# A change to a kernel

A Trainium2 kernel in Tile. Each change is traced through the code before it is run; then its result is given, and at the end why.

## The inputs

From the reference program:

~~~python
D_MODEL = 1024
BATCH = 1
SEQ = 512
DEPTH = 1
CHUNK = 64
N_META = 16
Q_BLOCK = 128
EPS = 1e-6
GLA_HEADS = 4
GLA_DK = 64
GLA_DV = 128
GLA_GATE_RANK = 16
GLA_TAU = 16.0
GLA_QK = GLA_HEADS * GLA_DK
GLA_VW = GLA_HEADS * GLA_DV
MLA_HEADS = 4
MLA_Q_RANK = 256
MLA_KV_RANK = 128
MLA_NOPE = 128
MLA_ROPE = 64
MLA_V = 128
MLA_OUT = MLA_HEADS * MLA_V
ROPE_BASE = 10000.0
D_MIX = GLA_VW + MLA_OUT
IN_WIDTHS = (GLA_QK, GLA_QK, GLA_VW, GLA_VW, GLA_GATE_RANK, MLA_Q_RANK, MLA_KV_RANK, MLA_ROPE)
D_IN = sum(IN_WIDTHS)
N_GROUPS = 8
EXPERTS_PER_GROUP = 8
N_EXPERTS = N_GROUPS * EXPERTS_PER_GROUP
TOP_K = 2
D_EXPERT = 512
MOE_BLOCK = 128
HG_HEADS = 8
HG_DK = 64
HG_DV = 64
HG_WIDTH = HG_HEADS * HG_DK
CONV_WIDTH = 512
CONV_K = 3
N_BRANCH = 2
PEER_HEADS = 8
PEER_NKEYS = 128
PEER_N = PEER_NKEYS * PEER_NKEYS
PEER_QDIM = 256
PEER_HALF = PEER_QDIM // 2
PEER_TOPK = 16
PEER_BLOCK = 128
IN_SPLITS = [HG_WIDTH] * 4 + [CONV_WIDTH] * 3 + [N_BRANCH * D_MODEL]
def setup_inputs(seed=0):
    out = dict(first_inputs(seed))
    for name, value in second_inputs(seed + 1).items():
        if name != "x":
            out[name + "_2"] = value
    return out
def setup_inputs(seed=0):
    import zlib
    import numpy as np
    out = dict(_drawn_inputs(seed))
    spreads = {}
    factors = {'mla_q_norm': 4.65,
     'mla_kv_norm': 3.791,
     'router_group_b': 11.61,
     'router_expert_b': 12.656,
     'hg_lb_logits_2': 4.142,
     'hg_out_norm_g_2': 12.171,
     'norm_final_g_2': 23.859,
     'gla_b_a': 3.236,
     'gla_out_norm': 6.238,
     'ffn_norm': 3.574,
     'norm_ffn_g_2': 10.805}
    for name, (base, spread) in spreads.items():
        noise = np.random.default_rng([zlib.crc32(name.encode()), seed]).standard_normal(out[name].shape)
        drawn = base * np.exp(spread * noise) if base else spread * noise
        out[name] = __import__('jax').numpy.asarray(drawn.astype(out[name].dtype))
    for name, factor in factors.items():
        out[name] = (out[name] * factor).astype(out[name].dtype)
    return out
~~~

## The kernel

This version passes the check below. Parts that the changes do not touch are left out, as marked.

~~~python
import math
from contextlib import ExitStack
import numpy as np
import concourse.bass as bass
import concourse.tile as tile
from concourse import mybir
from concourse._compat import with_exitstack
FT = mybir.dt.float32
FR = mybir.dt.float32r
BF = mybir.dt.bfloat16
F16 = mybir.dt.float16
I32 = mybir.dt.int32
U32 = mybir.dt.uint32
I8 = mybir.dt.int8
AF = mybir.ActivationFunctionType
OP = mybir.AluOpType
AX = mybir.AxisListType
PS = bass.MemoryType.PSUM
D = 1024
T = 512
NM = 16
L = T + NM
HL = L // 2
EPS = 1e-6
RING = 4
NEG = -1.0e30
_VECS = [("mix_norm", 8), ("gla_b_a", 2), ("gla_out_norm", 4), ("mla_q_norm", 2), ("mla_kv_norm", 1),
# ... lines 28 to 30 left out
VOFF = {}
# ... lines 32 to 35 left out
NV = _o
CONSTS = ["ident", "ones", "chunk_causal", "before", "blk4", "ones64"]
class K:
    pass
def _dbg(k, name, ap):
    if k.dbg is not None and name in k.dbg:
        k.nc.sync.dma_start(k.dbg[name], ap)
def split(k, pool, src, shape, tag, bufs, tags=None):
    nc = k.nc
    th, tl = tags or (tag + "h", tag + "l")
    hi = pool.tile(shape, FR, name=tag + "h", tag=th, bufs=bufs)
    lo = pool.tile(shape, FR, name=tag + "l", tag=tl, bufs=bufs)
    nc.scalar.activation(hi, src, AF.Copy)
    nc.vector.tensor_tensor(lo, src, hi.bitcast(FT), op=OP.subtract)
    return hi, lo
def mm3(k, outs, wh, wl, xh, xl, first=True, last=True):
    nc = k.nc
    kc = wh.shape[1]
    for c in range(kc):
        for n, (w, x) in enumerate(((wh, xh), (wh, xl), (wl, xh))):
            for o, s in outs:
                nc.tensor.matmul(o, w[:, c, :], x[:, c, s], start=first and c == 0 and n == 0,
                                 stop=last and c == kc - 1 and n == 2)
def phase_a(k):
    tc, nc, I = k.tc, k.nc, k.I
# ... lines 61 to 63 left out
    with ExitStack() as ctx:
        sb = ctx.enter_context(tc.tile_pool(name="a_sb", bufs=1, reuse_waits="tile"))
        wk = ctx.enter_context(tc.tile_pool(name="a_wk", bufs=2, reuse_waits="tile"))
        pools = ctx.enter_context(ExitStack())
        ps = pools.enter_context(tc.tile_pool(name="a_ps", bufs=2, reuse_waits="tile", space=PS))
        def pm(n=1, parts=128):
            if n == 1:
                t = ps.tile([128, 512], FT, name="mm", tag="mm", bufs=4)
            else:
                t = ps.tile([128, 2, 512], FT, name="uu", tag="uu", bufs=2)
            return t
        gain = lambda n, c: k.vecs[:, VOFF[n] + c:VOFF[n] + c + 1]
        xg = [sb.tile([128, 8, L], FR, name=f"xg{i}", tag="big", bufs=2) for i in range(2)]
        xh, xl = xg
        rstd = sb.tile([128, L], FT, name="rstd")
        pss = pm(2)
        rope = sb.tile([128, 2, L], FT, name="rope")
        nc.scalar.dma_start(rope, I["rope"])
        wa2 = sb.tile([80, 256], FT, name="wa2")
        nc.scalar.dma_start(wa2[64:80], I["w_a2"])
        rmask = sb.tile([128, L], FT, name="rmask")
# ... lines 85 to 87 left out
        mrow = sb.tile([1, 128], BF, name="mrow")
        nc.gpsimd.memset(mrow[:, 0:64], 1.0)
        nc.gpsimd.memset(mrow[:, 64:128], 0.0)
        nrow = sb.tile([1, 64], BF, name="nrow")
        nc.gpsimd.memset(nrow, NEG)
        for c in range(8):
# ... lines 94 to 97 left out
            sq = wk.tile([128, L], FT, name="sq", tag="t528", bufs=5)
# ... lines 99 to 104 left out
        rcol = sb.tile([128, 5], FT, name="rcol")
# ... lines 106 to 110 left out
        def wunit(w, c0, M, kc=8):
            return split(k, wk, w[:, :, c0:c0 + M], [128, kc, M], f"w{kc}", 2)
        def evac(dst, p, s=None):
            if s is None:
                nc.vector.tensor_tensor(dst.rearrange("p (a b) -> p a b", a=2), p[:dst.shape[0], :, :HL],
                                        r2[:dst.shape[0]], op=OP.mult)
            else:
                nc.vector.tensor_tensor(dst, p, rstd[:, s], op=OP.mult)
        def unit528(w, c0, M, dst):
            wh, wl = wunit(w, c0, M)
            p = pm(2)
            mm3(k, [(p[:M, i, :HL], s) for i, s in enumerate(halves)], wh, wl, xh, xl)
            evac(dst, p)
        def unit512(w, c0, dst):
            wh, wl = wunit(w, c0, 128)
            p = pm()
            mm3(k, [(p, X0)], wh, wl, xh, xl)
            evac(dst, p, X0)
        w = k.load(I["w_in0"], [128, 8, 208])
        X = sb.tile([80, L], FT, name="X")
        unit528(w, 128, 80, X)
        kv = sb.tile([128, L], FT, name="kv", tag="s2")
        unit528(w, 0, 128, kv)
        w = k.load(I["w_ink"], [128, 8, 256])
        kq = sb.tile([128, 4, L], FT, name="kq", tag="s10")
# ... lines 136 to 140 left out
        b = sb.tile([128, 2, L], FT, name="b", tag="s4")
        for c in range(2):
# ... lines 143 to 146 left out
            xa = wk.tile([128, L], FT, name="xa", tag="t528", bufs=5)
            e = wk.tile([128, L], FT, name="e", tag="t528", bufs=5)
            la = wk.tile([128, L], FT, name="la", tag="t528", bufs=5)
# ... lines 150 to 157 left out
        qz = sb.tile([128, 2, T], FT, name="qz")
# ... lines 159 to 164 left out
        dec = sb.tile([128, 2, 8], FT, name="dec")
        ke = sb.tile([128, 2, T], FT, name="ke")
        k2 = sb.tile([128, 2, L], FT, name="k2")
        for c in range(2):
            last = bx(c)[:, :, 63:64]
            nc.scalar.activation(dec[:, c], bx(c)[:, :, 63], AF.Exp, scale=1.0 / 16)
            eb = wk.tile([128, T], FT, name="eb", tag="t528", bufs=5)
            en = wk.tile([128, T], FT, name="en", tag="t528", bufs=5)
            el = wk.tile([128, L], FT, name="el", tag="t528", bufs=5)
# ... lines 174 to 184 left out
        vz = sb.tile([128, 5, 512], FT, name="vz")
# ... lines 186 to 197 left out
        def latent(z, n, cols, norm):
# ... lines 199 to 201 left out
            for c in range(kc):
                sq = wk.tile([128, L], FT, name="sq2", tag="t528", bufs=5)
# ... lines 204 to 206 left out
            rs = wk.tile([128, L], FT, name="rs", tag="t528", bufs=5)
# ... lines 208 to 213 left out
            hl = sb.tile([128, 2, kc, cols], FR, name=norm, tag="s5" if kc == 1 else "s8")
            hi, lo = hl[:, 0], hl[:, 1]
            for c in range(kc):
                y = wk.tile([128, L], FT, name="y", tag="t528", bufs=5)[:, :cols]
# ... lines 218 to 225 left out
        sr = sb.tile([128, 4, T], FT, name="sr")
# ... lines 227 to 233 left out
        qkn = sb.tile([128, 8, L], FT, name="qkn", tag="big", bufs=2)
# ... lines 235 to 240 left out
        vm = sb.tile([128, 5, 512], FT, name="vm", tag="s10")
# ... lines 242 to 249 left out
        qr = sb.tile([128, 2, T], FT, name="qr", tag="s4")
        for u in range(8):
# ... lines 252 to 260 left out
            else:
                t = wk.tile([128, T], FT, name="t", tag="t528", bufs=5)
                nc.vector.tensor_tensor(t, p, rope[:, 1, X0], op=OP.mult)
                nc.vector.tensor_tensor(qr[:, u - 6], qr[:, u - 6], t, op=OP.add)
        kr = sb.tile([128, L], FT, name="kr", tag="s2")
        t = wk.tile([128, L], FT, name="ts", tag="t528", bufs=5)
# ... lines 267 to 272 left out
        k2t = sb.tile([128, 5, 256], FT, name="k2t", tag="s5")
# ... lines 274 to 279 left out
        S = sb.tile([128, 2, 8, 128], FT, name="S", tag="s8")
# ... lines 281 to 294 left out
        Y = sb.tile([128, 8, T], FT, name="Y", tag="big", bufs=2)
        def gla(h):
# ... lines 297 to 302 left out
            att = wk.tile([128, 4, 128], FT, name="att", tag="t528", bufs=5)
# ... lines 304 to 313 left out
            sq = wk.tile([128, T], FT, name="sqo", tag="t528", bufs=5)
# ... lines 315 to 317 left out
            rs = wk.tile([128, T], FT, name="rso", tag="t528", bufs=5)
            nc.scalar.activation(rs, p2, AF.Sqrt, scale=1.0 / 128, bias=k.eps)
            nc.vector.reciprocal(rs, rs)
            y = wk.tile([128, T], FT, name="yo", tag="t528", bufs=5)
# ... lines 322 to 324 left out
        def mla_scores(h, j):
            a, c = h % 2, h // 2
            rows = slice(64 * a, 64 * a + 64)
            N = NM + 128 * (j + 1)
# ... lines 329 to 342 left out
            mx = wk.tile([128, 4], FT, name="mx", bufs=4)
            nc.vector.tensor_reduce(mx[:, 0:1], src, axis=AX.XY, op=OP.max, negate=True)
            nc.vector.tensor_scalar(mx[:, 1:2], mx[:, 0:1], scale, None, op0=OP.mult)
            P = wk.tile([128, L], FT, name="P", tag="P", bufs=3)
# ... lines 347 to 352 left out
        def mla_out(h, j, P, po):
# ... lines 354 to 358 left out
            PT = wk.tile([128, 5, 128], FT, name="PT", tag="PT", bufs=2)
# ... lines 360 to 366 left out
        for h in range(4):
            Ps = {0: mla_scores(h, 0)}
            gla(h)
            po = ps.tile([128, 512], FT, name="mm", tag="mm", bufs=4)
# ... lines 371 to 377 left out
        ps8 = ctx.enter_context(tc.tile_pool(name="a_ps8", bufs=1, reuse_waits="tile", space=PS))
        po = [ps8.tile([128, 512], FT, name=f"po{u}") for u in range(8)]
# ... lines 380 to 391 left out
def group_sums(k, p, c, sq, w=None):
    g = 32 * (c % 4)
    w = k.ones[:, 0:32] if w is None else w.to_broadcast([128, 32])
    k.nc.tensor.matmul(p[g:g + 32], w, sq, start=c < 4, stop=c >= 4, skip_group_check=True)
def group_cols(k, s, out):
    for j in range(T // 128):
        k.nc.tensor.matmul(out[:, j:j + 1], s[:, 128 * j:128 * j + 128], k.pick, start=True, stop=True)
def col_rsqrt(k, pool, v, tag):
    nc = k.nc
    tt, ts = nc.vector.tensor_tensor, nc.vector.tensor_scalar
    y, t = (pool.tile(list(v.shape), FT, name=f"{tag}{i}", bufs=1) for i in "yt")
    nc.scalar.activation(y, v, AF.Sqrt)
    nc.vector.reciprocal(y, y)
    tt(t, y, y, op=OP.mult)
    tt(t, t, v, op=OP.mult)
    ts(t, t, -0.5, 1.5, op0=OP.mult, op1=OP.add)
    tt(y, y, t, op=OP.mult)
    return y
def col_rows(k, p, y):
    for j in range(T // 128):
        k.nc.tensor.matmul(p[:, 128 * j:128 * j + 128], y[:, j:j + 1].to_broadcast([128, 128]), k.ident,
                           start=True, stop=True)
def token_rstd(k, wk, ps, x, n, out, tag="sq"):
    nc = k.nc
    p = ps()
    for c in range(len(x)):
        sq = wk.tile([128, T], FT, name="sq", tag=tag, bufs=3)
        nc.scalar.activation(sq, x[c], AF.Square)
        nc.tensor.matmul(p, k.ones, sq, start=c == 0, stop=c == len(x) - 1)
    nc.scalar.activation(out, p, AF.Sqrt, scale=1.0 / n, bias=k.eps)
    nc.vector.reciprocal(out, out)
def phase_b(k):
    tc, nc, I = k.tc, k.nc, k.I
    G, E = 16, 64
    gain = lambda n, c: k.vecs[:, VOFF[n] + c:VOFF[n] + c + 1]
    hx = k.hT[:, :, NM:]
    with ExitStack() as ctx:
        sb = ctx.enter_context(tc.tile_pool(name="b_sb", bufs=1, reuse_waits="tile"))
        wk = ctx.enter_context(tc.tile_pool(name="b_wk", bufs=2, reuse_waits="tile"))
        ps = ctx.enter_context(tc.tile_pool(name="b_ps", bufs=1, reuse_waits="tile", space=PS))
        k.ring2 = (ctx.enter_context(tc.tile_pool(name="b_ring", bufs=10, reuse_waits="tile")), 10)
        def pm(tag="m", bufs=2):
            return ps.tile([128, 512], FT, name="p" + tag, tag=tag, bufs=bufs)
        iof = sb.tile([128, 64], FT, name="iof")
        nc.gpsimd.iota(iof, pattern=[[1, 64]], base=0, channel_multiplier=0, allow_small_or_imprecise_dtypes=True)
        tid = sb.tile([128, 1], FT, name="tid")
        nc.gpsimd.iota(tid, pattern=[[1, 1]], base=1, channel_multiplier=1, allow_small_or_imprecise_dtypes=True)
        io1 = sb.tile([128, T], FT, name="io1")
        nc.gpsimd.iota(io1, pattern=[[1, T]], base=1, channel_multiplier=0, allow_small_or_imprecise_dtypes=True)
        onb = sb.tile([128, 128], BF, name="onb")
        nc.vector.tensor_copy(onb, k.ones)
        trb = sb.tile([128, 128], BF, name="trb")
        nc.vector.tensor_copy(trb, k.before)
        wr = sb.tile([128, 8, 72], FT, name="wr", tag="wr")
        nc.scalar.dma_start(wr, I["w_router"])
        rb = sb.tile([128, 72], FT, name="rb")
        nc.scalar.dma_start(rb, I["router_bias"])
        tt, ts, stt = nc.vector.tensor_tensor, nc.vector.tensor_scalar, nc.vector.scalar_tensor_tensor
        act = nc.scalar.activation
        gb = k.vecs[:, VOFF["ffn_norm"]:VOFF["ffn_norm"] + 8, None].to_broadcast([128, 8, 72])
        tt(wr, wr, gb, op=OP.mult)
        sums = pm("g", 1)
        lgp = [pm(tag) for tag in "xxoo"]
        for n, tag in enumerate(("xs", "xs", "yh", "yl")):
            sq = wk.tile([128, 2, T], FT, name="sq", tag=tag, bufs=1 + (tag == "xs"))
# ... lines 457 to 459 left out
        flat = lambda name, dt=FT: wk.tile([128, T], dt, name=name, tag="u", bufs=8)
# ... lines 461 to 464 left out
        v = sb.tile([128, 4], FT, name="v")
        ts(v, pt[:, 0:4], 1.0 / D, EPS, op0=OP.mult, op1=OP.add)
        rstd = col_rsqrt(k, sb, v, "rs")
        u3 = [sb.tile([128, 4, D], BF, name=f"u{n}") for n in range(3)]
        def rows(c4):
            for j in range(4):
                p = pm("m") if c4 or j < 2 else pm("r", 1)
                for c in range(4):
                    nc.tensor.transpose(p[:, 128 * c:128 * c + 128], hx[:, 4 * c4 + c, 128 * j:128 * j + 128], k.ident)
                a, b, c = (u[:, j, 512 * c4:512 * c4 + 512] for u in u3)
                r = flat("r")
                act(a, p, AF.Copy)
                tt(r, p, a, op=OP.subtract)
                act(b, r, AF.Copy)
                nc.gpsimd.tensor_tensor(c, r, b, op=OP.subtract)
# ... lines 480 to 483 left out
        lt = sb.tile([128, 4, 72], FT, name="lt", tag="wr")
# ... lines 485 to 488 left out
        sm = sb.tile([128, 24, 4], FT, name="sm")
        col = lambda i: sm[:, i]
        bc = lambda ap, n: ap[:, :, None].to_broadcast([128, 4, n])
        t8 = sb.tile([128, 4, 8], FT, name="t8")
# ... lines 493 to 495 left out
        tt(t8, gl, bc(col(0), 8), op=OP.is_equal)
        stt(t8, t8, -64.0, io8, op0=OP.mult, op1=OP.add)
        nc.vector.tensor_reduce(col(1), t8, axis=AX.X, op=OP.min)
        ts(col(1), col(1), 64.0, None, op0=OP.add)
        t9 = sb.tile([128, 4, 8], FT, name="t9")
        tt(t9, io8, bc(col(1), 8), op=OP.not_equal)
        ml = sb.tile([128, 4, 64], FT, name="ml")
        m8 = sb.tile([128, 4, 8], FT, name="m8")
        i8 = sb.tile([128, 4, 8], U32, name="i8")
# ... lines 505 to 509 left out
        e12 = sb.tile([128, 4, 2], FT, name="e12")
        nc.vector.tensor_copy(e12, i8[:, :, 0:2])
        o1 = sb.tile([128, 4, 64], FT, name="o1")
        o2 = sb.tile([128, 4, 64], FT, name="o2")
        tt(o1, io64, bc(e12[:, :, 0], 64), op=OP.is_equal)
        tt(o2, io64, bc(e12[:, :, 1], 64), op=OP.is_equal)
        mask = sb.tile([128, 4, 64], BF, name="mask")
        tt(mask, o1, o2, op=OP.add)
# ... lines 518 to 524 left out
        place = sb.tile([128, 4, 64], FT, name="place")
# ... lines 526 to 528 left out
        tt(t8, gl, bc(col(0), 8), op=OP.subtract)
# ... lines 530 to 534 left out
        ts(col(4), col(3), 1.0, None, op0=OP.add)
        nc.vector.reciprocal(col(4), col(4))
        tt(col(5), col(2), col(4), op=OP.mult)
        tt(col(6), col(5), col(3), op=OP.mult)
        tt(o1, o1, bc(col(5), 64), op=OP.mult)
        tt(o2, o2, bc(col(6), 64), op=OP.mult)
        tt(o1, o1, o2, op=OP.add)
        aux = sb.tile([128, 4, G, 17], BF, name="aux")
        rp = sb.tile([128, 3, 4], BF, name="rp")
        rest = sb.tile([128, 4], FT, name="rrest")
# ... lines 545 to 558 left out
        nr = sb.tile([128, 16], FT, name="nr")
        nri = sb.tile([1, 1], I32, name="nri")
# ... lines 561 to 565 left out
        def gather(g, place=place):
            sg = wk.tile([128, 4, 4, 32], BF, name="sg", bufs=2)
            for j in range(4):
                tt(sg[:, j], place[:, j, 4 * g:4 * g + 4, None].to_broadcast([128, 4, 32]), io32, op=OP.is_equal)
            xs = wk.tile([128, 8, 128], FT, name="xs", bufs=2)
            for c4 in range(2):
                p = pm("x", 2)
                for c in range(4):
                    o = slice(512 * c4 + 128 * c, 512 * c4 + 128 * c + 128)
                    for j in range(4):
                        for n, u in enumerate(u3):
                            nc.tensor.matmul(p[:, 128 * c:128 * c + 128], u[:, j, o], sg[:, j],
                                             start=j == 0 and n == 0, stop=j == 3 and n == 2)
                for c in range(4):
                    act(xs[:, 4 * c4 + c], p[:, 128 * c:128 * c + 128], AF.Copy, scale=gain("ffn_norm", 4 * c4 + c))
            pa = pm("m", 2)
            for j in range(4):
                nc.tensor.matmul(pa[:, 0:17], sg[:, j], aux[:, j, g], start=j == 0, stop=j == 3)
            ga = wk.tile([128, 4], FT, name="ga", bufs=2)
            t = wk.tile([128, 17], FT, name="gt", bufs=2)
            nc.vector.tensor_copy(t, pa[:, 0:17])
            t3 = t[:, 0:12].rearrange("p (a b) -> p a b", a=3)
            stt(t3, t3, 1.0, k.blk4[:, None, :].to_broadcast([128, 3, 4]), op0=OP.mult, op1=OP.mult,
                accum_out=ga[:, 0:1])
            tt(ga[:, 2:4], t[:, 12:15:2], t[:, 13:16:2], op=OP.add)
            tt(ga[:, 1:2], ga[:, 3:4], t[:, 16:17], op=OP.add)
            st = flat("st", FR)
            ts(st, io1, ga[:, 2:3], None, op0=OP.is_equal)
            return xs, ga, st
        def experts(g, nxt, after=None, which=None, early=()):
            xs, ga, st = nxt
            pg, pu = pm("g", 1), pm("r", 1)
            for p, n in ((pg, "expert_gate"), (pu, "expert_up")):
                for half in range(2):
                    ws, early = early or [k.load(I[n][4 * g + e, half], [128, 4, 512], which) for e in range(4)], ()
                    for c in range(4):
                        for e in range(4):
                            s = slice(32 * e, 32 * e + 32)
                            nc.tensor.matmul(p[s], xs[:, 4 * half + c, s], ws[e][:, c], start=half == 0 and c == 0,
                                             stop=half == 1 and c == 3, skip_group_check=True)
            hd = flat("hd")
            act(hd, pg, AF.Silu, scale=ga[:, 1:2])
            stt(hd, pu, ga[:, 1:2], hd, op0=OP.mult, op1=OP.mult)
            nxt = None if after is None else gather(after)
            p = pm("m", 2)
            for f in range(4):
                nc.tensor.transpose(p[:, 128 * f:128 * f + 128], hd[:, 128 * f:128 * f + 128], k.ident)
            ht = flat("ht").rearrange("p (a b) -> p a b", a=4)
            act(ht, p.rearrange("p (a b) -> p a b", a=4), AF.Copy)
            pd = [pm("x", 2) for _ in range(2)]
            for half in range(2):
                ws = [k.load(I["expert_down"][4 * g + e, half], [128, 2, 1024], which) for e in range(4)]
                for f in range(2):
                    for n in range(2):
                        for e in range(4):
                            s = slice(32 * e, 32 * e + 32)
                            nc.tensor.matmul(pd[n][s], ht[:, 2 * half + f, s], ws[e][:, f, 512 * n:512 * n + 512],
                                             start=half == 0 and f == 0, stop=half == 1 and f == 1,
                                             skip_group_check=True)
            yh = wk.tile([128, D], FR, name="yh", bufs=1)
            yl = wk.tile([128, D], FR, name="yl", bufs=1)
            for n in range(2):
                o = slice(512 * n, 512 * n + 512)
                nc.scalar.activation(yh[:, o], pd[n], AF.Copy, scale=ga[:, 0:1])
                stt(yl[:, o], pd[n], ga[:, 0:1], yh[:, o].bitcast(FT), op0=OP.mult, op1=OP.subtract)
            for c in range(8):
                p = pm("o", 2)
                nc.tensor.matmul(p, yh[:, 128 * c:128 * c + 128], st, start=True, stop=False)
                nc.tensor.matmul(p, yl[:, 128 * c:128 * c + 128], st, start=False, stop=True)
                tt(hx[:, c], hx[:, c], p, op=OP.add)
            return nxt
        nxt = gather(0)
        for g in range(G - 1):
            nxt = experts(g, nxt, g + 1 if g + 2 < G else None)
        early = [k.load(I["expert_gate"][4 * (G - 1) + e, 0], [128, 4, 512], 1) for e in range(4)]
        _, vals = nc.values_load_multi_w_load_instructions(
            nri[0:1, 0:1], min_val=0, max_val=15,
            skip_runtime_bounds_check_because="an expert holds no more than all 512 tokens")
        rest = sb.tile([128, 4, 64], FT, name="rest", tag="ml")
        nc.vector.tensor_copy(rest, place)
        with tc.For_i(0, vals[0], 1):
            ts(rest, rest, -32.0, None, op0=OP.add)
            for g in range(G):
                experts(g, gather(g, rest), which=2)
# ... lines 650 to 652 left out
LEVELS = (32, 16, 8, 4, 2, 1)
def phase_c(k):
    tc, nc, I = k.tc, k.nc, k.I
    gain = lambda n, c: k.vecs[:, VOFF[n] + c:VOFF[n] + c + 1]
    tt, ts, stt = nc.vector.tensor_tensor, nc.vector.tensor_scalar, nc.vector.scalar_tensor_tensor
    act = nc.scalar.activation
    hx = k.hT[:, :, NM:]
    with ExitStack() as ctx:
        sb = ctx.enter_context(tc.tile_pool(name="c_sb", bufs=1, reuse_waits="tile"))
        wk = ctx.enter_context(tc.tile_pool(name="c_wk", bufs=2, reuse_waits="tile"))
        ps = ctx.enter_context(tc.tile_pool(name="c_ps", bufs=1, reuse_waits="tile", space=PS))
        k.ring2 = (ctx.enter_context(tc.tile_pool(name="c_ring", bufs=2, reuse_waits="tile")), 2)
        hg = ctx.enter_context(ExitStack())
        hp = hg.enter_context(tc.tile_pool(name="c_hg", bufs=2, reuse_waits="tile"))
        def pm(tag="m", bufs=4):
            return ps.tile([128, 512], FT, name="p" + tag, tag=tag, bufs=4)
        def tmp(name, shape=(128, T), dt=FT):
            return wk.tile(list(shape), dt, name=name, tag="t", bufs=5)
        xh, xl = [sb.tile([128, 8, T], FR, name=f"xg{i}", tag="big", bufs=2) for i in range(2)]
        gg = sb.tile([128, 2, 8], FT, name="gg")
# ... lines 673 to 675 left out
        sums = [pm("h") for _ in range(2)]
# ... lines 677 to 688 left out
        rc = sb.tile([128, 3, 4], FT, name="rc")
        ts(rc[:, 0], pt[:, 0:4], 1.0 / D, EPS, op0=OP.mult, op1=OP.add)
        r1 = col_rsqrt(k, sb, rc[:, 0], "ra")
        tt(rc[:, 1], r1, r1, op=OP.mult)
        tt(rc[:, 1], rc[:, 1], pt[:, 4:8], op=OP.mult)
        ts(rc[:, 1], rc[:, 1], 1.0 / D, EPS, op0=OP.mult, op1=OP.add)
        tt(rc[:, 2], col_rsqrt(k, sb, rc[:, 1], "rb"), r1, op=OP.mult)
        r12 = sb.tile([128, 2, T], FT, name="r12")
# ... lines 697 to 702 left out
        for c in range(8):
            stt(hx[:, c], hx[:, c], gain("final_norm", c), p, op0=OP.mult, op1=OP.mult)
        _dbg(k, "x2T", hx)
        lm = sb.tile([128, len(LEVELS), 128], I8, name="lm")
        for i in range(len(LEVELS)):
            t = tmp("lmf")
            nc.scalar.dma_start(t[:, 0:128], I["level_masks"][:, i])
            nc.gpsimd.tensor_copy(lm[:, i], t[:, 0:128])
        rmask = sb.tile([128, T], FT, name="rmask")
        nc.gpsimd.memset(rmask, 1.0)
        nc.gpsimd.memset(rmask.rearrange("p (a b) -> p a b", b=64)[:, :, 0:1], 0.0)
        lb = sb.tile([128, 6, 4], FT, name="lb")
        l0, l1 = (k.vecs[:, VOFF[n]:VOFF[n] + 4] for n in ("lb0", "lb1"))
        tt(lb[:, 0], l0, l1, op=OP.max)
        tt(lb[:, 1], l0, lb[:, 0], op=OP.subtract)
        tt(lb[:, 2], l1, lb[:, 0], op=OP.subtract)
        act(lb[:, 1:3], lb[:, 1:3], AF.Exp)
        tt(lb[:, 3], lb[:, 1], lb[:, 2], op=OP.add)
        nc.vector.reciprocal(lb[:, 3], lb[:, 3])
        tt(lb[:, 4], lb[:, 1], lb[:, 3], op=OP.mult)
        ts(lb[:, 5], lb[:, 4], -1.0, 1.0, op0=OP.mult, op1=OP.add)
        pieces = {}
        def unit(name, i):
            if i % 2 == 0 or (name, i // 2) not in pieces:
                pieces[name, i // 2] = k.load(I["w2_" + name][i // 2], [128, 8, 256])
            w = pieces[name, i // 2]
            if i % 2:
                del pieces[name, i // 2]
            o = 128 * (i % 2)
            wh, wl = split(k, wk, w[:, :, o:o + 128], [128, 8, 128], "w8", 2)
            p = pm()
            mm3(k, [(p, slice(0, T))], wh, wl, xh, xl)
            return p
        v = hp.tile([128, 4, 512], FT, name="v", bufs=1)
# ... lines 737 to 748 left out
        ya = sb.tile([128, 4, T], FT, name="ya")
        yb = sb.tile([128, 4, T], FT, name="yb")
        def hg_in(i):
# ... lines 752 to 757 left out
            z["k"] = hp.tile([128, T], FT, name="k")
            ts(z["k"], f, -1.0, 1.0, op0=OP.mult, op1=OP.add)
            act(f, f, AF.Ln)
            z["b"] = hp.tile([128, T], FT, name="b")
            nc.vector.tensor_tensor_scan(z["b"], rmask, f, 0.0, op0=OP.mult, op1=OP.add)
            p = unit("hq", i)
            z["q"] = hp.tile([128, T], FT, name="q")
# ... lines 765 to 767 left out
            z["g"] = hp.tile([128, T], FT, name="g")
            tt(z["g"], p, r12[:, 0], op=OP.mult)
            act(z["g"], z["g"], AF.Silu)
            return z
        def conv(i):
            p = unit("cc", i)
            a = tmp("cc")
            act(a, p, AF.Copy)
            p = unit("ch", i)
            tt(a, p, a, op=OP.mult)
            tt(a, a, r12[:, 1], op=OP.mult)
            y = yb[:, i]
            ts(y, a, gain("conv2", i), None, op0=OP.mult)
            stt(y[:, 1:], a[:, :T - 1], gain("conv1", i), y[:, 1:], op0=OP.mult, op1=OP.add)
            stt(y[:, 2:], a[:, :T - 2], gain("conv0", i), y[:, 2:], op0=OP.mult, op1=OP.add)
            tt(y, y, r12[:, 0], op=OP.mult)
            p = unit("cb", i)
            tt(y, y, p, op=OP.mult)
        c64 = lambda t: t.rearrange("p (a b) -> p a b", b=64)
        def hg_core(i, z):
            q, kk, b = z["q"], z["k"], z["b"]
            last = c64(b)[:, :, 63:64]
            dec = hp.tile([128, 8], FT, name="dec")
            act(dec, c64(b)[:, :, 63], AF.Exp)
            k2 = hp.tile([128, T], FT, name="k2", bufs=1)
            tt(c64(k2), last.to_broadcast([128, 8, 64]), c64(b), op=OP.subtract)
            act(k2, k2, AF.Exp)
            tt(k2, kk, k2, op=OP.mult)
            qe = hp.tile([128, T], FT, name="qe", bufs=1)
            act(qe, b, AF.Exp)
            stt(qe, q, 0.125, qe, op0=OP.mult, op1=OP.mult)
            p = pm("h", 4)
            for j in range(4):
                nc.tensor.transpose(p[:, 128 * j:128 * j + 128], k2[:, 128 * j:128 * j + 128], k.ident)
            k2t = hp.tile([128, 4, 128], FT, name="k2t", bufs=1)
            act(k2t, p.rearrange("p (a b) -> p a b", a=4), AF.Copy)
            S = hp.tile([128, 8, 128], FT, name="S", bufs=1)
            nc.gpsimd.memset(S, 0.0)
            pz = [pm("h", 4), pm("h", 4)]
            cols = slice(128 * i, 128 * i + 128)
            for c in (0, 2, 4, 6, 1, 3, 5):
                r = slice(64 * (c % 2), 64 * (c % 2) + 64)
                nc.tensor.matmul(pz[c % 2][:, c // 2 * 128:c // 2 * 128 + 128], k2t[r, c // 2], v[r, c // 2, cols],
                                 start=True, stop=True)
            for c in range(7):
                for a in range(2):
                    r = slice(64 * a, 64 * a + 64)
                    pc = pz[c % 2][r, c // 2 * 128 + 64 * a:c // 2 * 128 + 64 * a + 64]
                    if c == 0:
                        nc.vector.tensor_copy(S[r, 1, r], pc)
                    else:
                        stt(S[r, c + 1, r], S[r, c, r], dec[r, c:c + 1], pc, op0=OP.mult, op1=OP.add)
            acc = [hp.tile([128, 4, 128], FT, name=f"acc{a}", bufs=1) for a in range(2)]
            def scores(kx, qx):
                ps = [pm("h", 4) for _ in range(2)]
                for j in range(4):
                    s = slice(128 * j, 128 * j + 128)
                    for a, p in enumerate(ps):
                        r = slice(64 * a, 64 * a + 64)
                        nc.tensor.matmul(p[:, s], kx[r, s], qx[r, s], start=True, stop=True)
                return [p.rearrange("p (a b) -> p a b", a=4) for p in ps]
            for a, p in enumerate(scores(kk, q)):
                stt(acc[a], p, 0.125, k.ident[:, None, :].to_broadcast([128, 4, 128]), op0=OP.mult, op1=OP.mult)
            for n, m in enumerate(LEVELS):
                w = lambda t: t.rearrange("p (a b) -> p a b", b=2 * m)
                bb = w(b)
                ref = bb[:, :, m - 1:m].to_broadcast([128, T // (2 * m), m])
                d = hp.tile([128, T], FT, name="d")
                tt(w(d)[:, :, 0:m], ref, bb[:, :, 0:m], op=OP.subtract)
                tt(w(d)[:, :, m:], bb[:, :, m:], ref, op=OP.subtract)
                act(d, d, AF.Exp)
                kx = hp.tile([128, T], FT, name="kx")
                qx = hp.tile([128, T], FT, name="qx")
                nc.gpsimd.memset(w(kx)[:, :, m:], 0.0)
                nc.gpsimd.memset(w(qx)[:, :, 0:m], 0.0)
                tt(w(kx)[:, :, 0:m], w(kk)[:, :, 0:m], w(d)[:, :, 0:m], op=OP.mult)
                stt(w(qx)[:, :, m:], w(q)[:, :, m:], 0.125, w(d)[:, :, m:], op0=OP.mult, op1=OP.mult)
                for a, p in enumerate(scores(kx, qx)):
                    nc.vector.copy_predicated(acc[a], lm[:, n, None, :].to_broadcast([128, 4, 128]), p)
            po = pm("h", 4)
            for j in range(4):
                for a in range(2):
                    nc.tensor.matmul(po[64 * a:64 * a + 64, 128 * j:128 * j + 128],
                                     v[:, j, 128 * i + 64 * a:128 * i + 64 * a + 64], acc[a][:, j], start=True,
                                     stop=False, skip_group_check=True)
                for c in (2 * j, 2 * j + 1):
                    if c:
                        s = slice(64 * c, 64 * c + 64)
                        nc.tensor.matmul(po[:, s], S[:, c], qe[:, s], start=False, stop=True, skip_group_check=True)
            sq = tmp("sq2")
            act(sq, po, AF.Square)
            p2 = pm("h", 4)
            nc.tensor.matmul(p2, k.ones64, sq, start=True, stop=True)
            rs = tmp("rs2")
            act(rs, p2, AF.Sqrt, scale=1.0 / 64, bias=k.eps)
            nc.vector.reciprocal(rs, rs)
            tt(rs, po, rs, op=OP.mult)
            stt(ya[:, i], rs, gain("hg_out_norm_g_2", i), z["g"], op0=OP.mult, op1=OP.mult)
        z = hg_in(0)
        for i in range(4):
            zn = hg_in(i + 1) if i < 3 else None
            hg_core(i, z)
            conv(i)
# ... lines 871 to 874 left out
        mp = ctx.enter_context(tc.tile_pool(name="c_mp", bufs=1, reuse_waits="tile"))
        ah, al, bh, bl = (mp.tile([128, 4, T], FR, name=n) for n in ("ah", "al", "bh", "bl"))
        m = mp.tile([128, 8, T], FT, name="m")
# ... lines 878 to 881 left out
        def branch(name, u, h, l):
            if u % 4 == 0:
                pieces[name] = k.load(I["w2_" + name][u // 4], [128, 4, 512])
            o = 128 * (u % 4)
            wh, wl = split(k, wk, pieces[name][:, :, o:o + 128], [128, 4, 128], "w8", 2)
            p = pm("h", 4)
            mm3(k, [(p, slice(0, T))], wh, wl, h, l)
            return p
# ... lines 890 to 898 left out
        mh, ml = [sb.tile([128, 8, T], FR, name=f"m{i}", tag="big", bufs=2) for i in range(2)]
# ... lines 900 to 912 left out
def phase_d(k):
    tc, nc, I = k.tc, k.nc, k.I
    gain = lambda n, c: k.vecs[:, VOFF[n] + c:VOFF[n] + c + 1]
    tt, ts, stt = nc.vector.tensor_tensor, nc.vector.tensor_scalar, nc.vector.scalar_tensor_tensor
    act = nc.scalar.activation
    hx = k.hT[:, :, NM:]
    NJ, JG, TB, ND, NB = 128, 4, 32, 384, 3
    NG = ND // TB
    G0 = 12
    with ExitStack() as ctx:
        dr = ctx.enter_context(tc.tile_pool(name="d_dram", bufs=1, space=bass.MemoryType.DRAM))
        sb = ctx.enter_context(tc.tile_pool(name="d_sb", bufs=1, reuse_waits="tile"))
        wk = ctx.enter_context(tc.tile_pool(name="d_wk", bufs=2, reuse_waits="tile"))
        pg = ctx.enter_context(tc.tile_pool(name="d_pg", bufs=2, reuse_waits="tile", space=PS))
        early = ctx.enter_context(ExitStack())
        ep = early.enter_context(tc.tile_pool(name="d_ep", bufs=1, reuse_waits="tile"))
        ps = early.enter_context(tc.tile_pool(name="d_ps", bufs=1, reuse_waits="tile", space=PS))
        def pm(tag="a", bufs=3):
            return (pg if tag == "g" else ps).tile([128, 512], FT, name="p" + tag, tag=tag, bufs=bufs)
        def tmp(name, n=T):
            return wk.tile([128, T], FT, name=name, tag="t", bufs=5)[:, :n]
        ek = ep.tile([128, 3584], FT, name="ek", tag="gs", bufs=2)
# ... lines 935 to 938 left out
        el = ep.tile([128, 4096], FT, name="el", tag="gs", bufs=2)
# ... lines 940 to 945 left out
        ioe = ep.tile([128, 128, 8], F16, name="ioe")
# ... lines 947 to 950 left out
        xh, xl = [sb.tile([128, 8, T], FR, name=f"xg{i}") for i in range(2)]
        ht = sb.tile([128, D], FT, name="ht")
# ... lines 953 to 961 left out
        gdr = dr.tile([NG, 128, NJ, TB], FT, name="gdr")
        stage = {}
        pieces = {}
        def u_chunk(j, dst):
            if j % 2 == 0:
                pieces["u"] = k.load(I["peer_u"][j // 2], [128, 2, 1024])
            w = pieces["u"][:, j % 2].rearrange("p (a b) -> p a b", a=8)
            with tc.high_priority(100):
                wh, wl = split(k, wk, w, [128, 8, 128], "w8", 3)
            pace[0] = wh[:, 0, 0:1].bitcast(FT)
            p = pm()
            mm3(k, [(p[:, :ND], slice(0, ND))], wh, wl, xh, xl)
            act(dst, p[:, :ND], AF.Gelu)
        def top16(vals, src, idx, n):
            nc.vector.max(vals[:, 0:8], src)
            nc.vector.max_index(idx[:, 0:8], vals[:, 0:8], src)
            r = ep.tile([128, 128], FT, name="rep", tag="rep", bufs=2)[:, :n]
            nc.vector.match_replace(r, vals[:, 0:8], src, -3.0e38)
            nc.vector.max(vals[:, 8:16], r)
            nc.vector.max_index(idx[:, 8:16], vals[:, 8:16], r)
        ia = sb.tile([128, 128], I32, name="ia")
        ib = sb.tile([128, 128], I32, name="ib")
        gg = sb.tile([128, 128], FT, name="gg")
        hk = ep.tile([128, 4, ND], F16, name="hk")
        def first(h):
            w = k.load(I["peer_wq"][h], [128, 8, 256])
            for side in range(2):
# ... lines 989 to 997 left out
                ix = ep.tile([128, 4, 16], U32, name="ix", bufs=2)
# ... lines 999 to 1001 left out
        def second(j):
            top = ep.tile([128, 8, 16], FT, name="top", bufs=2)
            pos = ep.tile([128, 8, 16], U32, name="pos", bufs=2)
# ... lines 1005 to 1012 left out
            sm = ep.tile([128, 8], FT, name="sm", bufs=2)
# ... lines 1014 to 1020 left out
            px = ep.tile([128, 4, 128], U32, name="px", bufs=1)
# ... lines 1022 to 1026 left out
            pxf = ep.tile([128, 4, 128], F16, name="pxf", bufs=1)
            nc.vector.tensor_copy(pxf, px)
            ts(pxf[:, 2], pxf[:, 2], -12.0, None, op0=OP.add)
            pm64 = ep.tile([128, 128], I8, name="pm64", bufs=1)
# ... lines 1031 to 1033 left out
            res = ep.tile([128, 2, 128], FT, name="res", bufs=2)
# ... lines 1035 to 1046 left out
            if j == NB:
                nc.vector.tensor_copy(gg, gt)
                n = ep.tile([128, 128], FT, name="nn", bufs=1)
# ... lines 1050 to 1053 left out
            else:
# ... lines 1055 to 1059 left out
                g = ep.tile([128, 128], FT, name="g15", bufs=1)
# ... lines 1061 to 1064 left out
        def gates():
            for tb in range(NG):
                gs = ep.tile([128, NJ, TB], FT, name="gs", tag="gs", bufs=2)
                for t8 in range(TB // 8):
                    t0 = tb * TB + 8 * t8
                    c = lambda n: hk[:, n, None, t0:t0 + 8].to_broadcast([128, 128, 8])
                    o1, o2, o3 = (ep.tile([128, 128, 8], F16, name=f"o{n}", bufs=2) for n in range(3))
# ... lines 1072 to 1087 left out
        def residual(po, j):
            for c in range(8):
                nc.tensor.matmul(po[c // 4][:, 128 * (c % 4):128 * (c % 4) + 128], hx[:, c, 128 * j:128 * j + 128],
                                 k.ident, start=False, stop=False, skip_group_check=True)
        def paced_rows():
            r = sb.tile([128, D], FT, name="rows", bufs=4)
            nc.gpsimd.tensor_copy(r[:, 0:1], pace[0])
            return r
        wt = sb.tile([128, 4, 32], FT, name="wt")
        def gathered_u():
            dots = sb.tile([128, 128], FT, name="dots")
# ... lines 1099 to 1109 left out
        def gathered_v():
            zz = [sb.tile([128, 4, 32], FT, name=f"zz{i}") for i in range(4)]
# ... lines 1112 to 1134 left out
        def pull(g, n):
            for _ in range(n):
                if next(g, 0) == 0:
                    return False
            return True
        def routing():
            for j in (NB, 0, 1, 2):
                yield from second(j)
            yield from gates()
# ... lines 1144 to 1146 left out
        for n in range(NJ):
            if n % JG == 0:
                st = stage[n // JG] = dr.tile([128, JG, ND], FT, name=f"st{n // JG}")
# ... lines 1150 to 1158 left out
        lp = ctx.enter_context(tc.tile_pool(name="d_lp", bufs=2, reuse_waits="tile"))
        po = ctx.enter_context(tc.tile_pool(name="d_po", bufs=1, reuse_waits="tile", space=PS))
        for j in range(NB):
            out[j] = [po.tile([128, 512], FT, name=f"o{j}{i}") for i in range(2)]
        ga = gathered_v()
        for g in range(NJ // JG):
            g4 = lp.tile([128, NG, JG, TB], FT, name="g4", bufs=2)
            nc.scalar.dma_start(g4, gdr[:, :, JG * g:JG * g + JG].rearrange("b p j t -> p b j t"))
            gl = lp.tile([128, JG, ND], FT, name="gl", bufs=2)
            nc.scalar.dma_start(gl, stage[g])
            for j in range(JG):
# ... lines 1170 to 1173 left out
                W = tmp("W", ND)
# ... lines 1175 to 1190 left out
        gain_row = sb.tile([128, D], FT, name="ht")
        nc.scalar.dma_start(gain_row, I["final_gain"])
        for j in [NB] + list(range(NB)):
            x = sb.tile([128, D], FT, name="rows", bufs=4)
            y = sb.tile([128, D], FT, name="rows", bufs=4)
            ss = lp.tile([128, 4], FT, name="ss", bufs=4)
# ... lines 1197 to 1206 left out
def body(ctx, tc, I, out, dbg=None, phases="abcd"):
    nc = tc.nc
    k = K()
    k.tc, k.nc, k.I, k.out, k.dbg = tc, nc, I, out, dbg
    cp = ctx.enter_context(tc.tile_pool(name="consts", bufs=1))
    rg = ctx.enter_context(tc.tile_pool(name="ring", bufs=RING))
    k.ring2, k.nload = (None, 0), 0
    def load(src, shape, which=None):
        three = len(src.shape) == 3
        pool, n2 = k.ring2
        k.nload += 1
        pool = rg if which == 1 or which is None and k.nload % (RING + n2) >= n2 else pool
        t = pool.tile([128, 2048], FT, name="w", tag="w")
        n = math.prod(shape[1:])
        v = t[:, :n]
        v3 = v.rearrange("p (a b) -> p a b", a=shape[1]) if len(shape) == 3 else v
        nc.sync.dma_start(v3 if three else v, src)
        return v3
    k.load = load
    k.hT = cp.tile([128, 8, L], FT, name="hT")
    k.vecs = cp.tile([128, NV], FT, name="vecs")
# ... lines 1228 to 1230 left out
    cst = cp.tile([128, len(CONSTS), 128], FT, name="cst")
    nc.scalar.dma_start(cst, I["consts"])
    k.ident, k.ones, k.cmask, k.before, blk4, k.ones64 = (cst[:, i] for i in range(len(CONSTS)))
    k.blk4, k.pick = blk4[:, 0:4], blk4[:, 4:5]
    k.eps = cp.tile([128, 1], FT, name="eps")
# ... lines 1236 to 1244 left out
def _fm(w):
    kk, n = w.shape
    return w.reshape(kk // 128, 128, n).transpose(1, 0, 2)
def _pieces(w, n=256):
    return np.ascontiguousarray(np.stack([_fm(w[:, i:i + n]).reshape(128, -1) for i in range(0, w.shape[1], n)]))
def _kpieces(w, kc=2):
    n = w.shape[1]
    return np.ascontiguousarray(w.reshape(-1, kc, 128, n).transpose(0, 2, 1, 3).reshape(-1, 128, kc * n))
def layout(inp):
    g = lambda n: np.asarray(inp[n])
    A = {}
# ... lines 1256 to 1267 left out
    idx = np.arange(128)
# ... lines 1269 to 1279 left out
    q, kk, v, r, al, ql, kvl, kr = np.split(w, np.cumsum([256, 256, 512, 512, 16, 256, 128]), axis=1)
    flat = lambda a: np.ascontiguousarray(_fm(a).reshape(128, -1))
    A["w_in0"] = flat(np.concatenate([kvl, kr, al], axis=1))
    A["w_ink"], A["w_inq"], A["w_inql"] = flat(kk), flat(q), flat(ql)
    A["w_inv"] = np.ascontiguousarray(np.stack([_fm(v[512 * i:512 * i + 512]).reshape(128, -1) for i in range(2)]))
    A["w_inr"] = _pieces(r)
    A["w_a2"] = np.ascontiguousarray(g("gla_w_a2")[0])
    wq = g("mla_w_qb")[0].reshape(256, 4, 192)
    nope, ro = wq[:, :, :128], wq[:, :, 128:]
    sw = np.concatenate([ro[:, :, 32:], ro[:, :, :32]], axis=2)
    A["w_qb"] = flat(np.concatenate([nope.reshape(256, 512), ro.reshape(256, 256), sw.reshape(256, 256)], axis=1))
    wkv = g("mla_w_kvb")[0].reshape(128, 4, 256)
    A["w_kvb"] = flat(np.concatenate([wkv[:, :, :128].reshape(128, 512), wkv[:, :, 128:].reshape(128, 512)], axis=1))
    A["w_out"] = _kpieces(g("w_out")[0])
    A["w_router"] = np.ascontiguousarray(_fm(np.concatenate([g("router_group_w")[0], g("router_expert_w")[0]], axis=1)))
    for n, kc in (("gate", 4), ("up", 4), ("down", 2)):
        w = g("expert_w_" + n)[0]
        e, kk, nn = w.shape
        A["expert_" + n] = np.ascontiguousarray(
            w.reshape(e, 2, kc, 128, nn).transpose(0, 1, 3, 2, 4)).reshape(e, 2, 128, kc * nn)
    s_, t_ = idx[:, None], idx[None, :]
    A["level_masks"] = np.ascontiguousarray(np.stack(
        [(s_ // (2 * m) == t_ // (2 * m)) & (s_ % (2 * m) < m) & (t_ % (2 * m) >= m) for m in LEVELS],
# ... lines 1303 to 1311 left out
    A["peer_wq"] = _pieces(g("peer_w_query_2")[0])
    A["peer_keys"] = np.ascontiguousarray(
        np.stack([g("peer_keys1_2")[0], g("peer_keys2_2")[0]], axis=1).reshape(16, 128, 128).transpose(2, 0, 1))
    A["peer_u"] = np.ascontiguousarray(
        g("peer_u_2")[0].reshape(128, 64, 2, 8, 128).transpose(1, 4, 2, 3, 0)).reshape(64, 128, 2048)
    A["peer_v"] = np.ascontiguousarray(g("peer_v_2")[0])
    A["final_gain"] = np.ascontiguousarray(np.broadcast_to(g("norm_final_g_2").reshape(1, D), (128, D)))
    A["peer_u_rows"] = np.ascontiguousarray(g("peer_u_2")[0])
    return A
def kernel(**inputs):
# ... lines 1322 to 1324 left out
    arrays, I = {}, {}
    for n, a in layout(inputs).items():
        arrays["in_" + n] = a
        I[n] = nc.dram_tensor("in_" + n, a.shape, mybir.dt.from_np(a.dtype), kind="ExternalInput").ap()
    out = nc.dram_tensor("out_0", (T, D), FT, kind="ExternalOutput").ap()
# ... lines 1330 to 1334 left out
~~~

## The check

Each version is built for the chip and then run in the instruction-level simulator with its race detector on. The run must end, and the outputs must be finite and agree with the reference within bounds. A version can fail by a data race, a semaphore race, a deadlock, NaN or inf, wrong values, a read of memory that it has not written, or a refusal by the build. The simulator fills memory that was never written with NaN and refuses most reads of bytes that still belong to an earlier tile. Tile gives a tile its slot at its first write; tiles of one tag take their slots in the order in which the code first writes them, while other ready work may be reordered; a deadlock over slots is found when the kernel is built.

## Change 1, to the kernel above

~~~diff
--- before.py
+++ after.py
@@ -650,7 +650,7 @@
         experts(G - 1, gather(G - 1), early=early)
     k.ring2 = (None, 0)
     _dbg(k, "h2T", hx)
-LEVELS = (32, 16, 8, 4, 2, 1)
+LEVELS = (4, 8, 16, 32)
 def phase_c(k):
     tc, nc, I = k.tc, k.nc, k.I
     gain = lambda n, c: k.vecs[:, VOFF[n] + c:VOFF[n] + c + 1]
@@ -703,11 +703,10 @@
         for c in range(8):
             stt(hx[:, c], hx[:, c], gain("final_norm", c), p, op0=OP.mult, op1=OP.mult)
         _dbg(k, "x2T", hx)
-        lm = sb.tile([128, len(LEVELS), 128], I8, name="lm")
-        for i in range(len(LEVELS)):
-            t = tmp("lmf")
-            nc.scalar.dma_start(t[:, 0:128], I["level_masks"][:, i])
-            nc.gpsimd.tensor_copy(lm[:, i], t[:, 0:128])
+        lm = sb.tile([128, 64 * len(LEVELS) + 128], I8, name="lm")
+        t = tmp("lmf")
+        nc.scalar.dma_start(t[:, :lm.shape[1]], I["level_masks"])
+        nc.gpsimd.tensor_copy(lm, t[:, :lm.shape[1]])
         rmask = sb.tile([128, T], FT, name="rmask")
         nc.gpsimd.memset(rmask, 1.0)
         nc.gpsimd.memset(rmask.rearrange("p (a b) -> p a b", b=64)[:, :, 0:1], 0.0)
@@ -784,6 +783,11 @@
             p = unit("cb", i)
             tt(y, y, p, op=OP.mult)
         c64 = lambda t: t.rearrange("p (a b) -> p a b", b=64)
+        acc = hp.tile([128, 8, 128], FT, name="acc", bufs=1)
+        near = [hp.tile([128, T], FT, name=f"near{r}", bufs=1) for r in (1, 2, 3)]
+        far = [hp.tile([128, T], FT, name=f"far{r}", bufs=1) for r in range(2)]
+        for t in (acc, *near[:2], *far):
+            nc.gpsimd.memset(t, 0.0)
         def hg_core(i, z):
             q, kk, b = z["q"], z["k"], z["b"]
             last = c64(b)[:, :, 63:64]
@@ -817,17 +821,33 @@
                         nc.vector.tensor_copy(S[r, 1, r], pc)
                     else:
                         stt(S[r, c + 1, r], S[r, c, r], dec[r, c:c + 1], pc, op0=OP.mult, op1=OP.add)
-            acc = [hp.tile([128, 4, 128], FT, name=f"acc{a}", bufs=1) for a in range(2)]
-            def scores(kx, qx):
-                ps = [pm("h", 4) for _ in range(2)]
-                for j in range(4):
-                    s = slice(128 * j, 128 * j + 128)
-                    for a, p in enumerate(ps):
-                        r = slice(64 * a, 64 * a + 64)
-                        nc.tensor.matmul(p[:, s], kx[r, s], qx[r, s], start=True, stop=True)
-                return [p.rearrange("p (a b) -> p a b", a=4) for p in ps]
-            for a, p in enumerate(scores(kk, q)):
-                stt(acc[a], p, 0.125, k.ident[:, None, :].to_broadcast([128, 4, 128]), op0=OP.mult, op1=OP.mult)
+            def scores(kx, qx, b, t0, t1, mask):
+                n = 128 // b * (t1 - t0)
+                p = pm("h", 4)
+                w = lambda t: t.rearrange("p (x y) -> p x y", y=b)[:, :, t0:t1]
+                for a in range(2):
+                    r = slice(64 * a, 64 * a + 64)
+                    for j in range(4):
+                        s = slice(128 * j, 128 * j + 128)
+                        o = (4 * a + j) * n
+                        nc.tensor.matmul(p[:, o:o + n], kx[r, s], w(qx[:, s])[r], start=True, stop=True)
+                g = [128, 8, 128 // b, t1 - t0]
+                nc.vector.copy_predicated(acc.rearrange("p g (x y) -> p g x y", y=b)[:, :, :, t0:t1],
+                                          mask.rearrange("p (x y) -> p x y", y=t1 - t0)[:, None].to_broadcast(g),
+                                          p[:, 0:8 * n].rearrange("p (g x y) -> p g x y", g=8, y=t1 - t0))
+            q8 = hp.tile([128, T], FT, name="q8", bufs=1)
+            ts(q8, q, 0.125, None, op0=OP.mult)
+            w4 = lambda t: t.rearrange("p (a b) -> p a b", b=4)
+            for r in range(4):
+                kx = near[r - 1] if r else kk
+                if r:
+                    d = hp.tile([128, T], FT, name="d")
+                    tt(w4(d)[:, :, 0:r], w4(b)[:, :, r:r + 1].to_broadcast([128, T // 4, r]), w4(b)[:, :, 0:r],
+                       op=OP.subtract)
+                    act(w4(d)[:, :, 0:r], w4(d)[:, :, 0:r], AF.Exp)
+                    tt(w4(kx)[:, :, 0:r], w4(kk)[:, :, 0:r], w4(d)[:, :, 0:r], op=OP.mult)
+                    nc.gpsimd.tensor_copy(w4(kx)[:, :, r:r + 1], w4(kk)[:, :, r:r + 1])
+                scores(kx, q8, 4, r, r + 1, lm[:, 32 * r:32 * r + 32])
             for n, m in enumerate(LEVELS):
                 w = lambda t: t.rearrange("p (a b) -> p a b", b=2 * m)
                 bb = w(b)
@@ -836,19 +856,15 @@
                 tt(w(d)[:, :, 0:m], ref, bb[:, :, 0:m], op=OP.subtract)
                 tt(w(d)[:, :, m:], bb[:, :, m:], ref, op=OP.subtract)
                 act(d, d, AF.Exp)
-                kx = hp.tile([128, T], FT, name="kx")
-                qx = hp.tile([128, T], FT, name="qx")
-                nc.gpsimd.memset(w(kx)[:, :, m:], 0.0)
-                nc.gpsimd.memset(w(qx)[:, :, 0:m], 0.0)
+                kx, qx = far[n % 2], hp.tile([128, T], FT, name="qx")
                 tt(w(kx)[:, :, 0:m], w(kk)[:, :, 0:m], w(d)[:, :, 0:m], op=OP.mult)
-                stt(w(qx)[:, :, m:], w(q)[:, :, m:], 0.125, w(d)[:, :, m:], op0=OP.mult, op1=OP.mult)
-                for a, p in enumerate(scores(kx, qx)):
-                    nc.vector.copy_predicated(acc[a], lm[:, n, None, :].to_broadcast([128, 4, 128]), p)
+                tt(w(qx)[:, :, m:], w(q8)[:, :, m:], w(d)[:, :, m:], op=OP.mult)
+                scores(kx, qx, 2 * m, m, 2 * m, lm[:, 128 + 64 * n:192 + 64 * n])
             po = pm("h", 4)
             for j in range(4):
                 for a in range(2):
                     nc.tensor.matmul(po[64 * a:64 * a + 64, 128 * j:128 * j + 128],
-                                     v[:, j, 128 * i + 64 * a:128 * i + 64 * a + 64], acc[a][:, j], start=True,
+                                     v[:, j, 128 * i + 64 * a:128 * i + 64 * a + 64], acc[:, 4 * a + j], start=True,
                                      stop=False, skip_group_check=True)
                 for c in (2 * j, 2 * j + 1):
                     if c:
@@ -1298,8 +1314,9 @@
         A["expert_" + n] = np.ascontiguousarray(
             w.reshape(e, 2, kc, 128, nn).transpose(0, 1, 3, 2, 4)).reshape(e, 2, 128, kc * nn)
     s_, t_ = idx[:, None], idx[None, :]
-    A["level_masks"] = np.ascontiguousarray(np.stack(
-        [(s_ // (2 * m) == t_ // (2 * m)) & (s_ % (2 * m) < m) & (t_ % (2 * m) >= m) for m in LEVELS],
+    A["level_masks"] = np.ascontiguousarray(np.concatenate(
+        [((s_ // 4 == t_ // 4) & (s_ <= t_))[:, r::4] for r in range(4)]
+        + [((s_ // (2 * m) == t_ // (2 * m)) & (s_ % (2 * m) < m))[:, idx % (2 * m) >= m] for m in LEVELS],
         axis=1).astype(np.float32))
     w = g("w_in_2")[0]
     for n, a, b in (("hq", 0, 512), ("hf", 512, 1024), ("hg", 1536, 2048), ("cb", 2048, 2560), ("cc", 2560, 3072),
~~~

### Trace

1. The diff, in order.
- `LEVELS` becomes (4, 8, 16, 32).
- `lm` becomes [128, 384] I8, filled by one DMA into a "t" tile and one GpSimd copy.
- New persistent `hp` tiles: `acc` [128,8,128], `near1..3`, `far0..1`. GpSimd zeroes all but `near3`.
- `scores` now writes one "h" bank for both values of `a`, then does `copy_predicated` into a strided part of `acc`.
- `q8` and a loop over r = 0..3 are new, replacing the diagonal `stt` and levels 2 and 1.
- The level loop drops its memsets and takes `kx` from `far`.
- The value matmul reads `acc[:, 4 * a + j]`.
- `layout` packs compact masks.

2. Masks. The near part gives four arrays `[:, r::4]` of 32 columns, 128 in all. The far part gives four arrays of 64 columns, 256 in all. The total of 384 equals `64 * len(LEVELS) + 128` and fits the 512-column "t" tile. The slices `32 * r` and `128 + 64 * n` reach 128 and 384 at their last trips. Column order is block first, then offset, as the rearrange with `y=t1 - t0` expects.

3. Does the algebra cover each pair s <= t of a 64-chunk once? Within a block of 4, column t%4 = r uses k_s·exp(b_r − b_s) for s < r and plain k at s = r. The mask `s_ <= t_` includes the diagonal. Levels 4 to 32 cover pairs split by a half-block boundary: exp(ref − b_s) on the key side and exp(b_t − ref) on the query side multiply to the right decay. `q8` carries 0.125 once. The factor is correct.

4. Are any bytes read unwritten? `near[0]` at r=1 writes offsets 0 and 1, with 2 and 3 zero from the memset. `near[1]` writes 0..2. `near[2]`, not zeroed, is written at 0:3 by `tt` and at 3:4 by the GpSimd copy, so it is complete. For r=0 `kx` is `kk`, complete. The near `d` is only touched at `0:r`. `qx` is written only at `m:`, but the matmul reads only `[:, :, t0:t1]` with t0 = m. These reads are closed.

5. Does stale data in `far` matter? `far[0]` serves m=4 and m=16. At m=16, offsets 16..31 of each 32 hold m=4 products or zeros. They become output rows s with s%32 >= 16, which the mask clears. The values are finite, since first-half exponents are not positive. `acc` itself is written at the same masked places for every i, and elsewhere keeps its memset zero. That is sound.

6. Shapes. Near: n = 128/4·1 = 32, 8n = 256 columns. Far m=4: n = 16·4 = 64, 8n = 512. Far m=32: n = 2·32 = 64, again exactly 512 fp32, one bank. Offset `o` ends at 7·64 + 64 = 512. A 3-D moving operand against a 2-D output already occurs in `gather` (`sg[:, j]`). The `copy_predicated` operands have one PSUM input, an I8 mask as before, and three free dimensions.

7. Space, because growth is about 8 KiB.
- Constants: `hT` 16896, `cst` 3072, `vecs` and `eps` some 350, so about 20.3 KB.
- Rings: 32768 + 16384.
- `sb`: 32768 + `r12` 4096 + `ya`, `yb` 16384 + `rmask` 2048 + `lm` 384 + small tiles about 350.
- `wk`: 10240 + 16384.
- `hp`: v 8192; b, k, q, g 16384; d and qx 8192; dec 64; k2 and qe 4096; k2t 2048; S 4096; acc 4096; near 6144; far 4096; q8 2048, together 59456.

The sum is near 211,600 bytes against about 208 KiB. Parts of `_VECS`, `body` and `hg_in` are left out, so the margin of about 1.2 KB is not exact, but the printed tiles fit. PSUM is still four "m" and four "h" banks.

8. Slots. `acc`, `near` and `far` are each allocated once, so no rotation can wait on them. `q8` is bufs=1 and its last reader in one `hg_core` precedes its next first write. No cycle over slots appears. Reuse of `far` and `acc` between trips is a tracked dependency within one tile.

9. What may overlap on TensorE inside the new `scores`? The lines are `r = slice(64 * a, 64 * a + 64)` and `nc.tensor.matmul(p[:, o:o + n], kx[r, s], w(qx[:, s])[r], start=True, stop=True)`. For a=0 the operands start at partition 0 with K=64, the upper row tile. For a=1 they start at partition 64, the lower row tile. Trips 0..3 write columns 0..4n of `p`; trips 4..7 write 4n..8n of the same `p`, on all four quadrants.

10. Is there a wait between trip 3 (a=0, j=3) and trip 4 (a=1, j=0)? Both are on the TensorE queue and both operands are ready, so only queue order remains. The Trainium skill's TensorE page says matmuls in distinct row groups run concurrently, starting about 4 ns apart. Completion in order does not keep the writes apart.

11. Is that overlap allowed in one bank? The Trainium skill's PSUM page says different row tiles may not access the same bank at the same time, software must order them, and two such writes into one bank and quadrant were measured to raise a collision. Tile supplies queue order alone for two TensorE writes, and its safe form is one PSUM tile per row tile.

12. Check against the removed code: `ps = [pm("h", 4) for _ in range(2)]` gave each `a` its own bank, and `pz[c % 2]` likewise separates row tiles. The change removes that separation in `scores`. Putting `a` outermost reduces the crossings to one per call, yet each of the eight calls per `hg_core` still has one.

13. Remaining place: the value matmul uses all 128 partitions of `acc[:, 4 * a + j]` and `S[:, c]`, so its row tile does not change. Its flags are unaltered.

14. Weighing: values, initialisation, masks and shapes close, and space looks to fit narrowly. The fault left is the pair of row tiles writing one "h" bank with no order, met first at r=0 of the first `hg_core`. A bank conflict is forecast, with doubt over whether the detector reports two TensorE writes to disjoint columns.

Verdict before the run: it fails with a data race (chance of passing: 42 in 100).

### Result

The version failed with a data race.

~~~text
PsumBankConflict: PSUM bank conflict (core 0): PE WRITE(ph_13028) and the earlier PE WRITE(ph_13028) both use PSUM bank 0, partitions 0-31, and nothing orders them: the earlier instruction is PE instruction #6560 and engine PE is only synchronized with PE instructions through #6542. PSUM collision: two Tensor Engine matmuls from different row tiles (stationary operands at SBUF partitions 0 and 64, tiling mode 64x128) write the same PSUM bank quadrant (partitions 0-127 and 0-127) without ordering. The PE array runs different row tiles of one tiling mode concurrently; on trn2 this is NRT error 1004 (PSUM_COLLISION) at 4 or more fp32 columns per matmul and silently wrong sums at 1-2 columns.
Prior Instruction I-13032 :  PE Matmult out=[dt.float32@ph_13028_set+96:[[512, 128], [1, 32]]] in=[dt.float32@q8_13026_set+384:[[512, 64], [4, 32]], dt.float32@k_12810_set+384:[[512, 64], [1, 128]]] start_tensor_calc=True stop_tensor_calc=True tile_size=(64, 128) tile_position=(0, 0) 
Current Instruction I-13033 :  PE Matmult out=[dt.float32@ph_13028_set+128:[[512, 128], [1, 32]]] in=[dt.float32@q8_13026_set+32768:[[512, 64], [4, 32]], dt.float32@k_12810_set+32768:[[512, 64], [1, 128]]] start_tensor_calc=True stop_tensor_calc=True tile_size=(64, 128) tile_position=(64, 0) 
~~~

## Trying a fix

Steps 9 to 12 found it: I-13032 (`a=0`, `j=3`, column 96) and I-13033 (`a=1`, `j=0`, column 128) are the r=0 trips 3 and 4, sharing `ph_13028`. A repair must give each `a` its own "h" bank inside `scores`.

~~~diff
--- before.py
+++ after.py
@@ -824,16 +824,16 @@
             def scores(kx, qx, b, t0, t1, mask):
                 n = 128 // b * (t1 - t0)
-                p = pm("h", 4)
                 w = lambda t: t.rearrange("p (x y) -> p x y", y=b)[:, :, t0:t1]
+                g = [128, 4, 128 // b, t1 - t0]
                 for a in range(2):
+                    p = pm("h", 4)
                     r = slice(64 * a, 64 * a + 64)
                     for j in range(4):
                         s = slice(128 * j, 128 * j + 128)
-                        o = (4 * a + j) * n
+                        o = j * n
                         nc.tensor.matmul(p[:, o:o + n], kx[r, s], w(qx[:, s])[r], start=True, stop=True)
-                g = [128, 8, 128 // b, t1 - t0]
-                nc.vector.copy_predicated(acc.rearrange("p g (x y) -> p g x y", y=b)[:, :, :, t0:t1],
-                                          mask.rearrange("p (x y) -> p x y", y=t1 - t0)[:, None].to_broadcast(g),
-                                          p[:, 0:8 * n].rearrange("p (g x y) -> p g x y", g=8, y=t1 - t0))
+                    nc.vector.copy_predicated(acc.rearrange("p g (x y) -> p g x y", y=b)[:, 4 * a:4 * a + 4, :, t0:t1],
+                                              mask.rearrange("p (x y) -> p x y", y=t1 - t0)[:, None].to_broadcast(g),
+                                              p[:, 0:4 * n].rearrange("p (g x y) -> p g x y", g=4, y=t1 - t0))
             q8 = hp.tile([128, T], FT, name="q8", bufs=1)
             ts(q8, q, 0.125, None, op0=OP.mult)
~~~

Each bank now receives one row tile, and a reused "h" slot waits for the `copy_predicated` that read it, which itself followed the matmuls. The widest call fills 4·64 = 256 columns, and the PSUM total stays at eight banks. Each call now takes two of the four "h" slots, as the removed code did. The remaining risk is a wrong value in the new masks or factors, hidden until now; the trace's algebra makes that unlikely. Chance of passing: 88 in 100.

The patched version passed the check.

The passing run confirms the cause and, for the inputs it ran, the masks and factors that the forecast left in doubt; the patched version was not run on a chip. It cures the fault and gives up the single `copy_predicated` per call for two. "A repair must give each `a` its own "h" bank": a real wait between the halves would also order the writes.

## Why change 1 failed

The rule, from the Trainium skill's PSUM page, is that different row tiles of one tiling mode may not write one bank quadrant at the same time, and software must order them; disjoint columns do not help.

A chip would be harmed: that page puts 4 or more fp32 columns per matmul at error 1004, and the narrowest matmuls in `scores` write 32 each.

The trace in hindsight. Steps 9 to 12 decided it, and they hold: the two row tiles, the one crossing per call, the shared bank and the lost separation.

Step 7 rested partly on left-out lines and said so. The build went through to a run, so space is settled. Step 14's doubt about two TensorE writes to disjoint columns is settled as well: the detector reports them. The first run stopped too early to settle the values; the patched version's pass settles them for the check's inputs.

To carry over. For matmuls of one tiling mode whose operands start at different partitions with K below 128 and that write one PSUM bank quadrant, check that each row tile gets its own bank or that a real wait or an explicit drain separates them; disjoint columns and queue order do not.
